# A change to a kernel

A Trainium2 kernel in raw Bass for eight cores. Each change is traced through the code before it is run; then its result is given, and at the end why.

## The inputs

From the reference program:

~~~python
D_MODEL = 1024
BATCH = 16
SEQ = 256
DEPTH = 1
DEC_BATCH = 2
DEC_SEQ = 1024
PAST_LEN = 256
GRID_W = 64
HEAD_DIM = 64
H_A = 8
H_B = 8
KV_B = 2
G_B = H_B // KV_B
W_A = H_A * HEAD_DIM
W_B = H_B * HEAD_DIM
KV_W_B = KV_B * HEAD_DIM
MIX_WIDTH = W_A + W_B
IN_WIDTH = 3 * W_A + W_B + 2 * KV_W_B
NA_ROWS = 8
NA_COLS = 16
SWA_WINDOW = 128
BLOCK = 128
D_FF = 2816
ROPE_THETA = 10000.0
EPS = 1e-6
NEG_INF = -1e30
def setup_inputs(seed: int = 0) -> dict:
    key = jax.random.key(seed)
    ks = jax.random.split(key, 24)
    nrm = lambda k, shape, s: jax.random.normal(k, shape, jnp.float32) * s
    gain = lambda k, shape: 1.0 + 0.01 * jax.random.normal(k, shape, jnp.float32)
    return {
        'x_prompt': nrm(ks[0], (BATCH, SEQ, D_MODEL), 1.0),
        'x_sample': nrm(ks[1], (DEC_BATCH, DEC_SEQ, D_MODEL), 1.0),
        'cache_a_k': nrm(ks[2], (DEC_BATCH, DEPTH, PAST_LEN, H_A, HEAD_DIM), 1.0),
        'cache_a_v': nrm(ks[3], (DEC_BATCH, DEPTH, PAST_LEN, H_A, HEAD_DIM), 1.0),
        'cache_b_k': nrm(ks[4], (DEC_BATCH, DEPTH, PAST_LEN, KV_B, HEAD_DIM), 1.0),
        'cache_b_v': nrm(ks[5], (DEC_BATCH, DEPTH, PAST_LEN, KV_B, HEAD_DIM), 1.0),
        'c': nrm(ks[6], (DEC_BATCH, D_MODEL), 1.0),
        'c_ctx': nrm(ks[7], (D_MODEL,), 1.0),
        'w_mod': nrm(ks[8], (DEPTH, D_MODEL, 6 * D_MODEL), 0.5 * D_MODEL ** -0.5),
        'b_mod': nrm(ks[9], (DEPTH, 6 * D_MODEL), 0.01),
        'g_mix_pre': gain(ks[10], (DEPTH, D_MODEL)),
        'g_mix_post': gain(ks[11], (DEPTH, D_MODEL)),
        'g_ffn_pre': gain(ks[12], (DEPTH, D_MODEL)),
        'g_ffn_post': gain(ks[13], (DEPTH, D_MODEL)),
        'w_in': nrm(ks[14], (DEPTH, D_MODEL, IN_WIDTH), D_MODEL ** -0.5),
        'rpb_a': nrm(ks[15], (DEPTH, H_A, 2 * NA_ROWS - 1, 2 * NA_COLS - 1), 0.1),
        'sink_b': nrm(ks[16], (DEPTH, KV_B, G_B), 0.5),
        'g_grp_a': gain(ks[17], (DEPTH, W_A)),
        'g_grp_b': gain(ks[18], (DEPTH, W_B)),
        'w_out': nrm(ks[19], (DEPTH, MIX_WIDTH, D_MODEL), MIX_WIDTH ** -0.5),
        'w_up': nrm(ks[20], (DEPTH, D_MODEL, 2 * D_FF), D_MODEL ** -0.5),
        'conv_w': nrm(ks[21], (DEPTH, 3, 2 * D_FF), 3 ** -0.5),
        'conv_b': nrm(ks[22], (DEPTH, 2 * D_FF), 0.01),
        'w_down': nrm(ks[23], (DEPTH, D_FF, D_MODEL), D_FF ** -0.5),
    }
~~~

## The kernel

This version passes the check below. Parts that the changes do not touch are left out, as marked.

~~~python
import numpy as np
import concourse.bass as bass
import concourse.mybir as mybir
from concourse.bass_utils import run_bass_kernel_spmd
F32 = mybir.dt.float32
BF16 = mybir.dt.bfloat16
AF = mybir.ActivationFunctionType
ALU = mybir.AluOpType
EPS = 1e-6
NEG = -30000.0
D = 1024
NW = 768
NO = 258
NKB = 514
DFF = 2816
NPAIR = 22
NWU = 14
NH2 = 772
HBW = 1161
SWW = 774
IN_SPECS = [
    ("xp", [512, D]), ("xw", [NW, D]), ("xh", [2, D]),
    ("ckt", [128, 5, 256]), ("cv", [128, 2, 640]),
    ("cst", [128, 304]), ("w_mod", [12, 128, 4096]), ("gateb", [2, 2, 2048]),
    ("w_a", [3, D, 512]), ("w_qb", [D, 512]), ("w_kv", [D, 256]),
    ("w_out", [128, 8 * D]), ("w_up", [NPAIR, 128, 2048]), ("w_down", [11, 128, 2048]),
    ("nabias", [4, 128, 2 * HBW]), ("swmask", [128, SWW]), ("ropeq", [128, 2 * NO]), ("ropek", [128, 2 * NKB]),
    ("ident", [128, 128]),
]
OUT_SPECS = [
# ... lines 31 to 34 left out
class Sem:
    def __init__(self, nc, name, plan):
        self.h = nc.alloc_semaphore(name)
        self.name = name
        self.plan = plan
        self.n = 0
    def tick(self, key, n=1):
        self.n += n
        self.plan[(self.name, key)] = self.n
        return n
    def at(self, key):
        return self.plan[(self.name, key)] if self.plan["full"] else self.plan.get((self.name, key), 1)
class Eng:
    def __init__(self, e):
        self.e = e
        self.seen = {}
    def wait_ge(self, sem, key):
        v = sem.at(key)
        if self.seen.get(sem.name, 0) < v:
            self.e.wait_ge(sem.h, v)
            self.seen[sem.name] = v
class Arena:
    def __init__(self, nc, lo, hi):
        self.nc, self.pos, self.hi = nc, lo, hi
    def take(self, name, shape, dtype, align=32):
        size = int(np.prod(shape[1:])) * mybir.dt.size(dtype)
        t = self.nc.alloc_sbuf_tensor_at(name, list(shape), dtype, offset=self.pos)
        self.pos += (size + align - 1) // align * align
        assert self.pos <= self.hi, (name, self.pos, self.hi)
        return t
def h2col(t):
    return 128 * t + t // 2 + (1 if t >= 4 else 0)
PAIRS_O = [4, 5, 6, 7, 0, 1, 2, 3]
UNITS_O = [(i, part) for i in PAIRS_O for part in (("c0", "c1", "b1", "b2") if i >= 4 else ("c0", "c1", "u1", "u2", "u3"))]
NUP = 16
def oa_segs(part):
    return {
        "c0": (258, [("C", 0, 0, 258, 0)]),
        "c1": (258, [("C", 1, 0, 258, 0)]),
        "u1": (452, [("W", 0, 0, 129, 0), ("W", 1, 0, 257, 129), ("W", 5, 193, 258, 386), ("W", 5, 0, 1, 451)]),
        "u2": (451, [("W", 2, 0, 258, 0), ("W", 4, 65, 258, 258)]),
        "u3": (258, [("W", 3, 0, 258, 0)]),
        "b1": (388, [("B", 0, 0, 129, 0), ("B", 1, 0, 257, 129), ("X", 0, 0, 258, 386)]),
        "b2": (386, [("B", 2, 1, 258, 0), ("B", 3, 129, 258, 257)]),
    }[part]
def unit_of(u):
    return (u // 8, u % 8, None) if u < NUP else (2,) + UNITS_O[u - NUP]
def first_of_pair(u):
    return u < NUP or unit_of(u)[2] == "c0"
def last_of_pair(u):
    return u < NUP or unit_of(u)[2] in ("b2", "u3")
def pair_no(u):
    return u if u < NUP else NUP + PAIRS_O.index(unit_of(u)[1])
def group_no(n):
    return n // 4
def attn(lo, hi):
    out, late = [], []
    for u in range(lo, hi + 2):
        st = []
        if u < hi:
            st.append(("qk", u))
        if u - 2 >= lo:
            st.append(("pv", u - 2))
            if last_of_pair(u - 2):
                n = pair_no(u - 2)
                st.append(("fin", n))
                if n % 4 == 3:
                    late.append((len(out) + 1, ("gn", n // 4)))
        st += [x for k, x in late if k == len(out)]
        out.append(st)
    out.append([x for k, x in late if k == len(out)])
    return out
def schedule():
    s = [("ns", 0), ("ns", 1), ("tp", 0), ("ns", 2), ("tp", 1), ("ns", 3), ("tp", 2), ("tp", 3)]
    s += [("cm", 2), ("cm", 3), ("cm", 0), ("cm", 1), ("mod", 0)]
    s += [("K", t) for t in range(4)] + [("kv", t) for t in range(4)]
    for c in range(4):
        s += [("qa", c), ("KT", c)]
    for k in range(8):
        s += [("ns", 4 + k)] if k < 6 else []
        s += [("V", k) if k < 4 else ("qb", k - 4)]
        s += [("tp", 3 + k)] if 1 <= k < 7 else []
    s += [("mod", 1)]
    wp = [("qaO", c) for c in range(4)] + [("kaW", c, g) for c in range(4) for g in range(2)]
    wp += [("gt", 4), ("gt", 5)]
    wp += [("qbO", c) for c in range(4)] + [("kbW", 0), ("kbW", 1), ("vbW",), ("vx",)] + [("vaW", t) for t in range(6)]
    pa = attn(0, NUP)
    done = 0
    for k, st in enumerate(pa):
        s += st
        upto = (k + 1) * len(wp) // len(pa)
        s += wp[done:upto]
        done = upto
    fill = [[("wo", 0, 0)], [("wo", 0, 1), ("cm", 6)], [("wo", 1, 0), ("ns", 10)], [("wo", 1, 1), ("cm", 7), ("t2", 0)],
            [("wo", 2, 0), ("ns", 11)], [("wo", 2, 1), ("t2", 1), ("cm", 8)], [("cm", 9), ("wo", 3, 0), ("ns", 12)],
            [("wo", 3, 1), ("t2", 2), ("mod2",)]]
    n = 0
    for st in attn(NUP, NUP + len(UNITS_O)):
        for x in st:
            s.append(x)
            if x[0] == "fin":
                s += fill[n]
                n += 1
    s += [("ns", 13), ("gt", 10), ("gt", 11), ("t2", 3), ("m2P",)]
    s += [("wo", 6, 0), ("wo", 6, 1), ("wo", 4, 0), ("wo", 4, 1), ("ns", 14), ("wo", 5, 0), ("wo", 5, 1), ("ns", 15)]
    s += [("up", 0), ("t2", 6), ("up", 1), ("ns", 16), ("t2", 4), ("up", 2), ("t2", 5), ("m2O",)]
    return s
SCHED = schedule()
UP_PP = [3, 0, 1, 2]
def bank_table():
    banks, before, owner = {}, {}, {}
    tn = pn = sn = an = 0
    for st in SCHED:
        k = st[0]
        if k in ("ns", "mod", "mod2", "m2P", "m2O", "fin"):
            continue
        if k == "cm" and st[1] < 4:
            b = (st[1] % 2,)
        elif k in ("tp", "KT"):
            b = (2 + tn % 2,)
            tn += 1
        elif k in ("K", "kv", "qa", "V", "qb"):
            b = (4 + pn % 4,)
            pn += 1
        elif k in ("qk", "gn"):
# ... lines 160 to 182 left out
        before[st] = prev
    return banks, before, owner
BANKS, BEFORE, LAST_OWNER = bank_table()
def evict_table():
    ev, n = {}, 0
    for st in SCHED:
# ... lines 189 to 192 left out
        elif k in ("qaO", "kaW", "vbW", "vx", "vaW"):
# ... lines 194 to 198 left out
EV = evict_table()
ROPES = [st for st in SCHED if st[0] in ("qbO", "kbW")]
Y_OF_NORM = {10: 0, 11: 1, 12: 2, 13: 3, 14: 6, 15: 4, 16: 5}
NORM_OF_Y = {y: i for i, y in Y_OF_NORM.items()}
def emit(nc, plan):
    di = {n: nc.dram_tensor(n, list(sh), F32, kind="ExternalInput") for n, sh in IN_SPECS}
    do = {n: nc.dram_tensor(n, list(sh), F32, kind="ExternalOutput") for n, sh in OUT_SPECS}
    pp = [nc.alloc_psum_tensor("pp%d" % i, [128, 1024], F32) for i in range(4)]
    ps = [pp[i // 2].ap()[:, 512 * (i % 2):512 * (i % 2) + 512] for i in range(8)]
    psb = [pp[i // 2].ap().bitcast(BF16)[:, 1024 * (i % 2):1024 * (i % 2) + 1024] for i in range(8)]
    pe, act, dve, pool, sp = Eng(nc.tensor), Eng(nc.scalar), Eng(nc.vector), Eng(nc.gpsimd), Eng(nc.sync)
    def sem(name):
        return Sem(nc, name, plan)
    pe_tp, pe_cm, pe_pj, pe_qk, pe_pv, pe_gn, pe_wo, pe_up, pe_down = (
        sem("pe_" + x) for x in ("tp", "cm", "pj", "qk", "pv", "gn", "wo", "up", "down"))
    act_norm, act_ev, act_attn, act_y, act_ffn = (sem("act_" + x) for x in ("norm", "ev", "attn", "y", "ffn"))
    dve_norm, dve_ev, dve_attn, dve_y, dve_ffn = (sem("dve_" + x) for x in ("norm", "ev", "attn", "y", "ffn"))
    pool_cast, pool_rope, pool_sq, pool_a = (sem("pool_" + x) for x in ("cast", "rope", "sq", "a"))
    l_id, l_cst, l_rope, l_ckv, l_swm, l_wo, l_wd, l_xh = (sem("l_" + x) for x in ("id", "cst", "rope", "ckv", "swm", "wo", "wd", "xh"))
    l_xp = [sem("l_xp%d" % i) for i in range(4)]
    l_xw = [sem("l_xw%d" % i) for i in range(6)]
    l_wm = [sem("l_wm%d" % i) for i in range(4)]
    l_w = {k: sem("l_w" + k) for k in ("ka", "qa", "va", "kv", "qb")}
# ... lines 222 to 228 left out
    cst = keep.take("cst_s", [128, 304], F32)
# ... lines 230 to 235 left out
    AB = keep.take("AB", [128, 2, 2, 16], F32)
# ... lines 237 to 244 left out
    w_s = {}
    for k in ("qa", "ka"):
        w_s[k] = r1.take("w" + k, [128, 8, 512], BF16)
    w_s["kv"] = r1.take("wkv", [128, 8, 256], BF16)
    for k in ("qb", "va"):
        w_s[k] = r1.take("w" + k, [128, 8, 512], BF16)
    hT_P = r1.take("hT_P", [128, 8, 512], BF16)
    hT_W = r1.take("hT_W", [128, 8, NW], BF16)
# ... lines 253 to 259 left out
    QT_O = q.take("QT_O", [128, 8, NO], BF16)
    KT_W = q.take("KT_W", [128, 4, NW], BF16)
    KB_W = q.take("KB_W", [128, NKB], BF16, 64)
    V_W = q.take("V_W", [128, 6, 512], BF16)
    V_B = q.take("V_B", [128, 512], BF16)
    V_X = q.take("V_X", [128, 128], BF16)
    KT_C = q.take("KT_C", [128, 5, 256], BF16)
    V_C = q.take("V_C", [128, 2, 640], BF16)
# ... lines 268 to 270 left out
    PT = [a.take("PT%d" % i, [128, 2, 512], BF16) for i in range(4)]
    k_lo = a.pos
    OT = [a.take("OT%d" % i, [128, 4, NO], F32) for i in range(2)]
# ... lines 274 to 281 left out
    wm = [a.take("wm%d" % i, [128, 8, 512], BF16) for i in range(2)]
# ... lines 283 to 303 left out
    QT_P = p_.take("QT_P", [128, 8, 512], BF16)
    KT_P = p_.take("KT_P", [128, 5, 512], BF16)
    V_P = p_.take("V_P", [128, 4, 640], BF16)
# ... lines 307 to 311 left out
    HB = [hb_.take("HB%d" % i, [128, 2, HBW], BF16) for i in range(2)]
# ... lines 313 to 317 left out
    SWM = sw_.take("SWM", [128, SWW], BF16)
# ... lines 319 to 333 left out
    def norm_rows(i):
        if i < 4:
            return xP[:, i, :], 128
        if i < 10:
            t = i - 4
            return (xO[:, t - 2, :] if t in (2, 3) else xws[t if t < 2 else t - 2][:]), 128
        return y_rows(Y_OF_NORM[i])[0:2]
    def y_rows(y):
        if y < 4:
            return xP[:, y, :], 128, 0
        if y < 6:
            return xO[:, y - 4, :], 128, 1
        return xH[0:2, :], 2, 1
    wup_v = di["w_up"].ap()
    MOD_SLOT = {2: 0, 3: 1, 0: 2, 1: 3}
    def mod_slot(jc):
        return MOD_SLOT[jc] if jc < 4 else jc % 2
    def tensor_program():
        def bank_free(st):
            for p in BEFORE.get(st, []):
# ... lines 354 to 356 left out
                elif k in ("qbO", "kbW"):
                    pe.wait_ge(dve_ev, p)
                elif k == "qk":
                    pe.wait_ge(act_attn, ("exp", p[1]))
# ... lines 361 to 371 left out
        def transposes(st, i):
            p = norm_rows(i)[1]
            pe.wait_ge(l_id, "all")
            pe.wait_ge(dve_norm, ("xn", i))
            for kc in range(8):
                ins = pe.e.transpose(out=psb[BANKS[st][0]][:, kc * 128:kc * 128 + p], in_=xn[i % 2][0:p, kc * 128:(kc + 1) * 128], identity=identb[0:p, 0:p])
            ins.then_inc(pe_tp.h, pe_tp.tick(st))
        def contract(pb, lhsT, rhs, first=None):
            for kc in range(8):
                if first is not None:
                    pe.wait_ge(first[kc], (first[8], kc))
                ins = pe.e.matmul(pb, lhsT=lhsT(kc), rhs=rhs(kc), start=(kc == 0), stop=(kc == 7))
            return ins
        def project(st):
            k = st[0]
            pb = ps[BANKS[st][0]]
            if k in ("K", "kv", "V", "qa", "qb"):
                piece = {"K": "ka", "kv": "kv", "V": "va", "qa": "qa", "qb": "qb"}[k]
                w = w_s[piece]
                pe.wait_ge(l_w[piece], "all")
                ts = slice(st[1] * 128, (st[1] + 1) * 128)
                if k in ("qa", "qb"):
                    ins = contract(pb[:, 0:512], lambda kc: w[:, kc, ts], lambda kc: hT_P[:, kc, :])
                else:
                    n = 256 if k == "kv" else 512
                    first = [dve_norm] * 8 + ["hP"] if st == ("K", 0) else None
                    ins = contract(pb[:, 0:n], lambda kc: hT_P[:, kc, ts], lambda kc: w[:, kc, 0:n], first)
            elif k == "KT":
                pe.wait_ge(pool_cast, ("kv", st[1]))
                for c in range(5):
                    ins = pe.e.transpose(out=psb[BANKS[st][0]][:, c * 128:(c + 1) * 128], in_=kbf[st[1]][:, c * 128:(c + 1) * 128], identity=identb[:])
            elif k in ("qaO", "qbO"):
                w = w_s[k[0:2]]
                cs = slice(st[1] * 128, (st[1] + 1) * 128)
                first = [act_norm if kc % 2 else dve_norm for kc in range(8)] + ["hW"] if st == ("qaO", 0) else None
                ins = contract(pb[:, 0:NO], lambda kc: w[:, kc, cs], lambda kc: hT_W[:, kc, 255:513], first)
            elif k == "kaW":
                cs, g0 = slice(st[1] * 128, (st[1] + 1) * 128), 384 * st[2]
                ins = contract(pb[:, 0:384], lambda kc: w_s["ka"][:, kc, cs], lambda kc: hT_W[:, kc, g0:g0 + 384])
            elif k == "kbW":
                g0 = 127 + 257 * st[1]
                ins = contract(pb[:, 0:257], lambda kc: w_s["kv"][:, kc, 0:128], lambda kc: hT_W[:, kc, g0:g0 + 257])
# ... lines 414 to 423 left out
        def condition(st):
            jc = st[1]
            pe.wait_ge(act_norm, "sT")
            pe.wait_ge(l_wm[mod_slot(jc)], jc)
            for ct in range(4):
                o = (jc % 2) * 8 + ct * 2
                for kc in range(8):
                    ins = pe.e.matmul(ps[BANKS[st][0]][:, o:o + 2], lhsT=wm[mod_slot(jc)][:, kc, ct * 128:(ct + 1) * 128], rhs=sT[:, kc, :],
                                      start=(kc == 0), stop=(kc == 7))
            ins.then_inc(pe_cm.h, pe_cm.tick(st))
        def gate(st):
            jc = st[1]
            pe.wait_ge(l_wm[mod_slot(jc)], jc)
            for kc in range(8):
                ins = pe.e.matmul(ps[BANKS[st][0]][0:2, :], lhsT=sT[:, kc, :], rhs=wm[mod_slot(jc)][:, kc, :], start=(kc == 0), stop=(kc == 7))
            ins.then_inc(pe_cm.h, pe_cm.tick(st))
# ... lines 440 to 534 left out
        def up_part(u, lo, hi):
            g, gv = u // 2, u % 2
            pu = pp[UP_PP[u % 4]]
            for kc in range(8):
                ins = pe.e.matmul(pu[:, lo:hi], lhsT=wu[g % NWU][:, kc, gv, :], rhs=h2T[:, kc, lo:hi], start=(kc == 0), stop=(kc == 7))
            return ins
        for st in SCHED:
# ... lines 542 to 605 left out
    def y_banks(y):
        if y < 7:
            return [ps[BANKS[("wo", y, hf)][0]] for hf in range(2)]
        b = 2 * UP_PP[(y - 7) % 4]
        return [ps[b], ps[b + 1]]
    def evict(eng, st, scaled, plain):
        k = st[0]
        pb = ps[BANKS[st][0]]
        pbt = psb[BANKS[st][0]]
        if k in ("tp", "t2"):
            eng.wait_ge(pe_tp, st)
        else:
            eng.wait_ge(pe_pj, st)
        if k in ("K", "kv", "V"):
            w = 256 if k == "kv" else 512
            return plain({"K": stg_k, "kv": stg_kv, "V": stg_v}[k][:, st[1], :], pb[:, 0:w])
        if k == "qa":
            return scaled(QT_P[:, st[1], :], pb[:, :])
        if k == "qb":
            return scaled(QT_P[:, 4 + st[1], :], pb[:, :])
        if k == "KT":
            return plain(KT_P[:, :, st[1] * 128:(st[1] + 1) * 128], pbt[:, 0:640].rearrange("p (c n) -> p c n", c=5))
        if k == "tp":
            i = st[1]
            dst, c0 = (hT_P, 128 * i) if i < 4 else (hT_W, 128 * (i - 4))
            return plain(dst[:, :, c0:c0 + 128], pbt[:, :].rearrange("p (c n) -> p c n", c=8))
        if k == "t2":
            src = pbt[:, :].rearrange("p (c n) -> p c n", c=8)
            if st[1] == 6:
                return plain(h2T[:, :, 514:NH2:257], src[:, :, 0:2])
            c0 = h2col(st[1])
            return plain(h2T[:, :, c0:c0 + 128], src)
        if k == "qaO":
            return scaled(QT_O[:, st[1], :], pb[:, 0:NO])
        if k == "kaW":
            return plain(KT_W[:, st[1], 384 * st[2]:384 * st[2] + 384], pb[:, 0:384])
        if k == "vaW":
            return plain(V_W[:, st[1], :], pb[:, :])
        if k == "vbW":
            return plain(V_B[:], pb[:, :])
        return plain(V_X[0:2, :], pb[0:2, 0:128])
    def scalar_program():
        def scaled(o, i):
            return act.e.activation(out=o, in_=i, func=AF.Copy, scale=0.125)
        def plain(o, i):
            return act.e.activation(out=o, in_=i, func=AF.Copy)
        def norm_stats(i):
            rows_, p = norm_rows(i)
            sm = smN[0:p, i % 4, :]
            if i < 4:
                act.wait_ge(l_xp[i], "in")
            elif i < 10:
                act.wait_ge(l_xw[i - 4], "in")
            else:
                act.wait_ge(dve_y, ("x", Y_OF_NORM[i], 1))
            if i >= 4:
                act.wait_ge(dve_norm, ("xn", i - 4))
            if i < 10:
                act.e.activation(out=junk[0:p, :], in_=rows_, func=AF.Square, accum_out=sm[:, 0:1]).then_inc(act_norm.h, act_norm.tick(("ssq", i)))
                act.wait_ge(dve_norm, "eps")
                act.wait_ge(act_norm, ("ssq", i))
            else:
                act.wait_ge(dve_norm, ("ssq", i))
            act.e.activation(out=sm[:, 1:2], in_=sm[:, 0:1], func=AF.Ln, scale=1.0 / D, bias=epsb[0:p, 0:1]).then_inc(act_norm.h, act_norm.tick(("ln", i)))
            act.wait_ge(act_norm, ("ln", i))
            act.e.activation(out=sm[:, 1:2], in_=sm[:, 1:2], func=AF.Exp, scale=-0.5).then_inc(act_norm.h, act_norm.tick(("rstd", i)))
        def post_stats(y, hf, pe_sem, junk_):
            _, p, _ = y_rows(y) if y < 7 else (None, 128, None)
# ... lines 674 to 682 left out
            act.wait_ge(act_y, ("ysq", y, 1))
            act.e.activation(out=sm[:, 3:4], in_=sm[:, 1:2], func=AF.Ln, scale=1.0 / D, bias=sm[:, 2:3]).then_inc(act_y.h, act_y.tick(("yln", y)))
            act.wait_ge(act_y, ("yln", y))
            act.e.activation(out=sm[:, 3:4], in_=sm[:, 3:4], func=AF.Exp, scale=-0.5).then_inc(act_y.h, act_y.tick(("yrs", y)))
        act.wait_ge(l_cst, "all")
        act.e.activation(out=sT[:], in_=condT, func=AF.Silu).then_inc(act_norm.h, act_norm.tick("sT"))
        act.e.activation(out=esT[:], in_=sinkT, func=AF.Exp).then_inc(act_norm.h, act_norm.tick("es"))
        for st in SCHED:
            k = st[0]
            if st == ("K", 0):
                act.wait_ge(l_w["ka"], "all")
                for t in range(6):
                    act.e.dma_start(out=xO[:, t - 2, :] if t in (2, 3) else xws[t if t < 2 else t - 2][:],
                                    in_=di["xw"].ap()[t * 128:(t + 1) * 128, :]).then_inc(l_xw[t].h, l_xw[t].tick("in", 16))
            if k == "ns":
                norm_stats(st[1])
            elif EV.get(st) == "act":
                evict(act, st, scaled, plain).then_inc(act_ev.h, act_ev.tick(st))
            elif k == "mod" and st[1] == 1:
                act.wait_ge(dve_norm, "AB0")
                for t in range(4, 10):
                    act.wait_ge(act_ev if EV[("tp", t)] == "act" else dve_ev, ("tp", t))
                for kc in range(1, 8, 2):
                    act.e.activation(out=hT_W[:, kc, :], in_=hT_W[:, kc, :], func=AF.Identity, bias=AB[:, 0, 1, 2 * kc + 1:2 * kc + 2],
                                     scale=AB[:, 0, 0, 2 * kc + 1:2 * kc + 2]).then_inc(act_norm.h, act_norm.tick(("hW", kc)))
            elif k == "qk":
                u = st[1]
                width = 512 if u < NUP else oa_segs(unit_of(u)[2])[0]
# ... lines 711 to 713 left out
                src = pp[BANKS[st][0] // 2].ap().rearrange("p (h n) -> p h n", h=2)[:, :, 0:width]
                act.e.activation(out=PT[u % 4][:, :, 0:width], in_=src, func=AF.Exp).then_inc(act_attn.h, act_attn.tick(("exp", u)))
            elif k == "fin":
                n = st[1]
# ... lines 718 to 721 left out
                else:
                    act.wait_ge(pe_pv, max(u for u in range(NUP, NUP + len(UNITS_O)) if pair_no(u) == n))
                    sums = ps[5][:, 0:NO]
                w = 256 if n < NUP else NO
                R = Rb[n % 2][:, 0:w]
# ... lines 727 to 748 left out
        for g in range(NPAIR):
            for gv in range(2):
# ... lines 751 to 754 left out
                act.e.activation(out=ta[g % 2][gv][:], in_=pp[UP_PP[u % 4]][:, 0:NH2], func=AF.Identity, bias=cbT[:, ch:ch + 1],
                                 scale=cwT[:, ch, 1:2]).then_inc(act_ffn.h, act_ffn.tick(("mid", u)))
            act.wait_ge(dve_ffn, ("taps", 2 * g))
            act.e.activation(out=ta[g % 2][0][:], in_=ta[g % 2][0][:], func=AF.Silu).then_inc(act_ffn.h, act_ffn.tick(("silu", g)))
        for d in range(6):
            for hf in range(2):
                post_stats(7 + d, hf, pe_down, fyjunk)
    PRIOR = {4: 0, 5: 1, 6: 2, 7: 3, 8: 4, 9: 5, 10: 6, 11: 7, 12: 8}
    def vector_program():
        def scaled(o, i):
            return dve.e.tensor_scalar_mul(out=o, in0=i, scalar1=0.125)
        def plain(o, i):
            return dve.e.tensor_copy(out=o, in_=i)
        def norm_scale(i):
            rows_, p = norm_rows(i)
            if i >= 10:
                dve.wait_ge(pool_rope, "end")
                dve.wait_ge(dve_y, ("x", Y_OF_NORM[i], 1))
                dve.wait_ge(act_norm, ("rstd", i - 4))
                dve.e.scalar_tensor_tensor(out=junk[0:p, :], in0=rows_, scalar=1.0, in1=rows_, op0=ALU.mult, op1=ALU.mult,
                                           accum_out=smN[0:p, i % 4, 0:1]).then_inc(dve_norm.h, dve_norm.tick(("ssq", i)))
            dve.wait_ge(act_norm, ("rstd", i))
            if i >= 2:
                dve.wait_ge(pe_tp, ("tp", i - 2) if i - 2 < 10 else ("t2", Y_OF_NORM[i - 2]))
            dve.e.tensor_scalar_mul(out=xn[i % 2][0:p, :], in0=rows_, scalar1=smN[0:p, i % 4, 1:2]).then_inc(dve_norm.h, dve_norm.tick(("xn", i)))
        def modulate(dst, w, kc, rr):
            return dve.e.tensor_scalar(out=dst, in0=dst, scalar1=AB[:, w, 0, 2 * kc + rr:2 * kc + rr + 1],
                                       scalar2=AB[:, w, 1, 2 * kc + rr:2 * kc + rr + 1], op0=ALU.mult, op1=ALU.add)
        def scales(w):
            dve.wait_ge(dve_norm, ("cm", 6 * w + 3))
            dve.e.scalar_tensor_tensor(out=AB[:, w, 0, :], in0=AB[:, w, 0, :], scalar=1.0, in1=gcol[:, w, :],
                                       op0=ALU.add, op1=ALU.mult).then_inc(dve_norm.h, dve_norm.tick("AB%d" % w))
        def post_norm(y, hf, yt):
            rows_, p, rr = y_rows(y) if y < 7 else (y_rows(y - 7)[0], 128, 0 if y < 11 else 1)
# ... lines 789 to 813 left out
        for st in SCHED:
# ... lines 815 to 817 left out
            elif EV.get(st) == "dve":
                if k == "vx":
                    dve.wait_ge(dve_norm, "eps")
                evict(dve, st, scaled, plain).then_inc(dve_ev.h, dve_ev.tick(st))
            elif k == "cm":
                jc = st[1]
                w, ab = jc // 6, 0 if jc % 6 >= 2 else 1
                o = (jc % 2) * 8
                dve.wait_ge(l_cst, "all")
                dve.wait_ge(pe_cm, st)
                dve.e.tensor_tensor(out=AB[:, w, ab, o:o + 8], in0=ps[BANKS[st][0]][:, o:o + 8], in1=bcol[:, w, ab, o:o + 8],
# ... lines 829 to 831 left out
            elif k == "mod":
                if st[1] == 0:
                    dve.wait_ge(dve_norm, ("cm", 1))
                    dve.wait_ge(dve_norm, "AB0")
                    for t in range(4):
                        dve.wait_ge(act_ev if EV[("tp", t)] == "act" else dve_ev, ("tp", t))
                    for kc in range(8):
                        modulate(hT_P[:, kc, :], 0, kc, 0).then_inc(dve_norm.h, dve_norm.tick(("hP", kc)))
                else:
                    for t in range(4, 10):
                        dve.wait_ge(act_ev if EV[("tp", t)] == "act" else dve_ev, ("tp", t))
                    for kc in range(0, 8, 2):
                        modulate(hT_W[:, kc, :], 0, kc, 1).then_inc(dve_norm.h, dve_norm.tick(("hW", kc)))
            elif k == "gt":
                jc = st[1]
                w, hf = jc // 6, jc % 2
                dve.wait_ge(l_bg[w], "all")
                dve.wait_ge(pe_cm, st)
                dve.e.tensor_tensor(out=bg[w][:, hf, 0, :], in0=ps[BANKS[st][0]][0:2, :], in1=bg[w][:, hf, 0, :],
                                    op=ALU.add).then_inc(dve_norm.h, dve_norm.tick(st))
                dve.wait_ge(dve_norm, st)
                dve.e.tensor_tensor(out=bg[w][:, hf, 0, :], in0=bg[w][:, hf, 0, :], in1=bg[w][:, hf, 1, :],
                                    op=ALU.mult).then_inc(dve_norm.h, dve_norm.tick(("gate", jc)))
            elif k in ("qbO", "kbW"):
                r = ROPES.index(st)
                w = NO if k == "qbO" else 257
                t0, t1 = rtmp[2 * (r % 2)][:, 0:w], rtmp[2 * (r % 2) + 1][:, 0:w]
                pb = ps[BANKS[st][0]][:, 0:w]
                dve.wait_ge(l_rope, "all")
                if r == 0:
                    dve.wait_ge(s_kv, "all")
                    dve.wait_ge(pool_cast, ("kv", 3))
                if r >= 2:
                    dve.wait_ge(pool_rope, r - 2)
# ... lines 866 to 930 left out
    def gpsimd_program():
        def load_mod(jc):
            slot = mod_slot(jc)
            pool.e.dma_start(out=wm[slot][:].rearrange("p k n -> p (k n)"), in_=di["w_mod"].ap()[jc]).then_inc(l_wm[slot].h, l_wm[slot].tick(jc, 16))
        def load_w(k, src):
            pool.e.dma_start(out=w_s[k][:], in_=src.rearrange("(k p) n -> p k n", p=128)).then_inc(l_w[k].h, l_w[k].tick("all", 16))
        def load_hb(i):
            pool.e.dma_start(out=HB[i % 2][:].rearrange("p h n -> p (h n)"), in_=di["nabias"].ap()[i]).then_inc(l_hb[i % 2].h, l_hb[i % 2].tick(i, 16))
        def load_up(g):
            pool.e.dma_start(out=wu[g % NWU][:].rearrange("p k v n -> p (k v n)"), in_=wup_v[g]).then_inc(l_wu[g % NWU].h, l_wu[g % NWU].tick(g, 16))
        def load_down(k):
            pool.e.dma_start(out=wd[:, 2 * k:2 * k + 2, :].rearrange("p g n -> p (g n)"), in_=di["w_down"].ap()[k]).then_inc(l_wd.h, l_wd.tick("all", 16))
        pool.e.dma_start(out=identb[:], in_=di["ident"].ap()).then_inc(l_id.h, l_id.tick("all", 16))
        for jc in (2, 3, 0, 1):
            load_mod(jc)
        load_w("ka", di["w_a"].ap()[0])
        load_w("kv", di["w_kv"].ap())
        load_w("qa", di["w_a"].ap()[1])
        load_w("va", di["w_a"].ap()[2])
        load_w("qb", di["w_qb"].ap())
        pool.e.dma_start(out=KT_C[:].rearrange("p c n -> p (c n)"), in_=di["ckt"].ap().rearrange("p c n -> p (c n)")).then_inc(l_ckv.h, l_ckv.tick("k", 16))
        pool.e.dma_start(out=V_C[:].rearrange("p c n -> p (c n)"), in_=di["cv"].ap().rearrange("p c n -> p (c n)")).then_inc(l_ckv.h, l_ckv.tick("all", 16))
        pool.wait_ge(pe_cm, ("cm", 2))
        load_mod(4)
        pool.wait_ge(pe_cm, ("cm", 3))
        load_mod(5)
        nwu = 0
        for st in SCHED:
            k = st[0]
            if k in ("K", "kv", "V"):
                t = st[1]
                src = {"K": stg_k, "kv": stg_kv, "V": stg_v}[k][:, t, :]
                pool.wait_ge(act_ev if EV[st] == "act" else dve_ev, st)
                if k == "K":
                    ins = pool.e.tensor_copy(out=kbf[t][:, 0:512], in_=src)
                elif k == "V":
                    ins = pool.e.tensor_copy(out=V_P[:, t, 0:512], in_=src)
                else:
                    pool.e.tensor_copy(out=V_P[:, t, 512:640], in_=src[:, 128:256])
                    ins = pool.e.tensor_copy(out=kbf[t][:, 512:640], in_=src[:, 0:128])
                ins.then_inc(pool_cast.h, pool_cast.tick(st))
            elif st == ("kaW", 3, 1):
                pool.wait_ge(pe_pj, st)
                pool.e.dma_start(out=wo[:].rearrange("p c n -> p (c n)"), in_=di["w_out"].ap()).then_inc(l_wo.h, l_wo.tick("all", 16))
                pool.wait_ge(pe_pj, ("KT", 3))
                pool.e.dma_start(out=SWM[:], in_=di["swmask"].ap()).then_inc(l_swm.h, l_swm.tick("all", 16))
            elif k == "gt" and st[1] < 6 or k == "cm" and st[1] >= 6:
                pool.wait_ge(pe_cm, st)
                load_mod(st[1] + 2)
            elif k in ("qbO", "kbW"):
# ... lines 981 to 984 left out
                dst = QT_O[:, 4 + st[1], :] if k == "qbO" else KB_W[:, 257 * st[1]:257 * st[1] + 257]
                pool.wait_ge(l_rope, "all")
                pool.wait_ge(dve_ev, st)
                pool.e.tensor_tensor(out=t1, in0=t1, in1=table, op=ALU.mult).then_inc(pool_rope.h, pool_rope.tick(("sin", r)))
                pool.wait_ge(pool_rope, ("sin", r))
# ... lines 990 to 1027 left out
    LAST_PROJ = [st for st in SCHED if st[0] in ("qaO", "kaW", "qbO", "kbW", "vbW", "vx", "vaW")][-1]
    def sync_program():
        def load_x(dst, src, sem_):
            sp.e.dma_start(out=dst, in_=src).then_inc(sem_.h, sem_.tick("in", 16))
        sp.e.dma_start(out=cst[:], in_=di["cst"].ap()).then_inc(l_cst.h, l_cst.tick("all", 16))
        for t in range(4):
            load_x(xP[:, t, :], di["xp"].ap()[t * 128:(t + 1) * 128, :], l_xp[t])
        sp.e.dma_start(out=bg[0][:].rearrange("r h b n -> r (h b n)"), in_=di["gateb"].ap()[0]).then_inc(l_bg[0].h, l_bg[0].tick("all", 16))
        load_x(xH[:], di["xh"].ap(), l_xh)
        for st in SCHED:
            k = st[0]
            if k in ("K", "kv", "V"):
                ts = slice(st[1] * 128, (st[1] + 1) * 128)
                sp.wait_ge(act_ev if EV[st] == "act" else dve_ev, st)
                if k == "kv":
                    sp.e.dma_start(out=do["nbk"].ap()[ts, :], in_=stg_kv[:, st[1], 0:128]).then_inc(s_kv.h, s_kv.tick((st, "k"), 16))
                    sp.e.dma_start(out=do["nbv"].ap()[ts, :], in_=stg_kv[:, st[1], 128:256]).then_inc(s_kv.h, s_kv.tick("all", 16))
                elif k == "K":
                    sp.e.dma_start(out=do["nak"].ap()[ts, :], in_=stg_k[:, st[1], :]).then_inc(s_k.h, s_k.tick("all", 16))
                else:
                    sp.e.dma_start(out=do["nav"].ap()[ts, :], in_=stg_v[:, st[1], :]).then_inc(s_v.h, s_v.tick("all", 16))
            elif st == ("mod", 1):
                sp.wait_ge(pe_tp, ("tp", 9))
                sp.wait_ge(act_norm, ("ssq", 9))
                sp.e.dma_start(out=rope_q[:].rearrange("p t n -> p (t n)"), in_=di["ropeq"].ap()).then_inc(l_rope.h, l_rope.tick("q", 16))
                sp.e.dma_start(out=rope_k[:].rearrange("p t n -> p (t n)"), in_=di["ropek"].ap()).then_inc(l_rope.h, l_rope.tick("all", 16))
            elif k == "gt":
                w, hf = st[1] // 6, st[1] % 2
                if w == 1:
                    for y in (6, 4, 5):
                        sp.wait_ge(dve_y, ("yst", y))
                sp.wait_ge(dve_norm, ("gate", st[1]))
                for rr in range(2):
                    src = bass.AP(bg[w], rr * 2048 + hf * 1024, [[2048, 1], [0, 128], [1, 512]])
                    sp.e.dma_start(out=Gbc[:, rr, hf * 512:(hf + 1) * 512], in_=src).then_inc(l_gate[w].h, l_gate[w].tick("all", 16))
            elif st == ("qk", NUP + len(UNITS_O) - 1):
                sp.wait_ge(pe_qk, st[1])
                sp.e.dma_start(out=bg[1][:].rearrange("r h b n -> r (h b n)"), in_=di["gateb"].ap()[1]).then_inc(l_bg[1].h, l_bg[1].tick("all", 16))
        for d in range(6):
            x_ap = y_rows(d)[0]
            dst = do["y_p"].ap()[d * 128:(d + 1) * 128, :] if d < 4 else do["y_s"].ap()[(d - 4) * 128:(d - 3) * 128, :]
            for hf in range(2):
                sl = slice(hf * 512, (hf + 1) * 512)
                sp.wait_ge(dve_y, ("x", 7 + d, hf))
                sp.e.dma_start(out=dst[:, sl], in_=x_ap[:, sl]).then_inc(s_y.h, s_y.tick(d, 16))
        sp.wait_ge(s_y, 5)
# ... lines 1074 to 1078 left out
def build_program():
    plan = {"full": False}
    emit(bass.Bass("TRN2", target_bir_lowering=False), plan)
    plan["full"] = True
    nc = bass.Bass("TRN2", target_bir_lowering=False)
    emit(nc, plan)
    return nc
def _window(j):
    if j in (1, 2):
        rows = [4 * j - 4 + k for k in range(12)]
    elif j == 0:
        rows = [4, 5, 6, 7, 0, 1, 2, 3, 4, 5, 6, 7]
    else:
        rows = [8, 9, 10, 11, 12, 13, 14, 15, 8, 9, 10, 11]
    win = np.concatenate([64 * r + np.arange(64) for r in rows])
    if j >= 2:
        win[752:768] = 64 * (4 * j - 5) + np.arange(48, 64)
    return win
# ... lines 1097 to 1100 left out
    done = np.zeros((NO, 1024), bool)
# ... lines 1102 to 1133 left out
def _rope(pos):
    inv = (1.0 / (10000.0 ** (np.arange(16, dtype=np.float32) / 16))).astype(np.float32)
    cos = np.zeros((64, len(pos)), np.float32)
    sin = np.zeros((64, len(pos)), np.float32)
    for d in range(64):
        ang = ((pos // 64 if d < 32 else pos % 64).astype(np.float32) * inv[d % 16]).astype(np.float32)
        cos[d] = np.cos(ang)
        sin[d] = np.sin(ang) * (-1.0 if d % 32 < 16 else 1.0)
    return np.stack([np.concatenate([cos, cos], 0), np.concatenate([sin, sin], 0)], 1)
_CACHE = {}
def kernel(x_prompt, x_sample, cache_a_k, cache_a_v, cache_b_k, cache_b_v, c, c_ctx,
# ... lines 1145 to 1164 left out
    gpost = [f(g_mix_post[0]), f(g_ffn_post[0])]
    gateb = np.stack([np.stack([bm[2 + 3 * w].reshape(2, 512), gpost[w].reshape(2, 512)], 1).reshape(2048) for w in range(2)])
    shared = {
        "w_mod": f(f(w_mod[0]).reshape(8, 128, 12, 512).transpose(2, 1, 0, 3).reshape(12, 128, 4096)),
        "gateb": f(np.stack([gateb, gateb], 1)),
        "w_a": f(np.stack([w_in[:, 512:1024], w_in[:, 0:512], w_in[:, 1024:1536]])),
        "w_qb": f(w_in[:, 1536:2048][:, order]),
# ... lines 1172 to 1179 left out
    for core in range(8):
# ... lines 1181 to 1191 left out
        bias = np.full((8, 128, HBW), NEG, np.float32)
# ... lines 1193 to 1210 left out
    R = res.results
# ... lines 1212 to 1220 left out
~~~

## The check

Each version is built for the chip and then run in the instruction-level simulator with its race detector on. The run must end, and the outputs must be finite and agree with the reference within bounds. A version can fail by a data race, a semaphore race, a deadlock, NaN or inf, wrong values, a read of memory that it has not written, or a refusal by the build. The simulator fills memory that was never written with NaN and refuses most reads of bytes that still belong to an earlier tile.

## Change 1, to the kernel above

~~~diff
--- before.py
+++ after.py
@@ -21,7 +21,7 @@
 IN_SPECS = [
     ("xp", [512, D]), ("xw", [NW, D]), ("xh", [2, D]),
     ("ckt", [128, 5, 256]), ("cv", [128, 2, 640]),
-    ("cst", [128, 304]), ("w_mod", [12, 128, 4096]), ("gateb", [2, 2, 2048]),
+    ("cst", [128, 304]), ("w_mod", [D, 6 * D]), ("gateb", [2, 2, 2048]),
     ("w_a", [3, D, 512]), ("w_qb", [D, 512]), ("w_kv", [D, 256]),
     ("w_out", [128, 8 * D]), ("w_up", [NPAIR, 128, 2048]), ("w_down", [11, 128, 2048]),
     ("nabias", [4, 128, 2 * HBW]), ("swmask", [128, SWW]), ("ropeq", [128, 2 * NO]), ("ropek", [128, 2 * NKB]),
@@ -106,25 +106,25 @@
     return out
 def schedule():
     s = [("ns", 0), ("ns", 1), ("tp", 0), ("ns", 2), ("tp", 1), ("ns", 3), ("tp", 2), ("tp", 3)]
-    s += [("cm", 2), ("cm", 3), ("cm", 0), ("cm", 1), ("mod", 0)]
-    s += [("K", t) for t in range(4)] + [("kv", t) for t in range(4)]
+    s += [("cm", 2), ("cm", 3), ("cm", 0), ("cm", 1), ("mod", 0, 0)]
+    s += [("kv", t) for t in range(4)] + [("K", t) for t in range(4)]
     for c in range(4):
         s += [("qa", c), ("KT", c)]
-    for k in range(8):
-        s += [("ns", 4 + k)] if k < 6 else []
-        s += [("V", k) if k < 4 else ("qb", k - 4)]
-        s += [("tp", 3 + k)] if 1 <= k < 7 else []
-    s += [("mod", 1)]
-    wp = [("qaO", c) for c in range(4)] + [("kaW", c, g) for c in range(4) for g in range(2)]
-    wp += [("gt", 4), ("gt", 5)]
-    wp += [("qbO", c) for c in range(4)] + [("kbW", 0), ("kbW", 1), ("vbW",), ("vx",)] + [("vaW", t) for t in range(6)]
+    s += [("V", t) for t in range(4)] + [("qb", 0), ("qb", 1), ("qb", 2), ("ns", 4), ("qb", 3), ("ns", 5), ("tp", 4)]
+    wp = [("kaW", c, 0) for c in range(4)] + [("kaW", c, 1) for c in range(4)] + [("qaO", c) for c in range(4)]
+    wp += [("gt", 4), ("gt", 5)] + [("vaW", t) for t in range(6)]
+    wp += [("qbO", c) for c in range(4)] + [("kbW", 0), ("kbW", 1), ("vbW",), ("vx",)]
+    rows_in = [[("ns", 6), ("tp", 5)], [("ns", 7), ("tp", 6), ("mod", 1, 0)], [("ns", 8), ("tp", 7)], [("ns", 9), ("tp", 8)], [("tp", 9), ("mod", 1, 1)]]
     pa = attn(0, NUP)
     done = 0
     for k, st in enumerate(pa):
         s += st
-        upto = (k + 1) * len(wp) // len(pa)
-        s += wp[done:upto]
-        done = upto
+        if k < len(rows_in):
+            s += rows_in[k]
+        if k >= 3:
+            upto = (k - 2) * len(wp) // (len(pa) - 3)
+            s += wp[done:upto]
+            done = upto
     fill = [[("wo", 0, 0)], [("wo", 0, 1), ("cm", 6)], [("wo", 1, 0), ("ns", 10)], [("wo", 1, 1), ("cm", 7), ("t2", 0)],
             [("wo", 2, 0), ("ns", 11)], [("wo", 2, 1), ("t2", 1), ("cm", 8)], [("cm", 9), ("wo", 3, 0), ("ns", 12)],
             [("wo", 3, 1), ("t2", 2), ("mod2",)]]
@@ -150,7 +150,7 @@
             continue
         if k == "cm" and st[1] < 4:
             b = (st[1] % 2,)
-        elif k in ("tp", "KT"):
+        elif k == "KT" or k == "tp" and st[1] < 4:
             b = (2 + tn % 2,)
             tn += 1
         elif k in ("K", "kv", "qa", "V", "qb"):
@@ -345,6 +345,7 @@
             return xO[:, y - 4, :], 128, 1
         return xH[0:2, :], 2, 1
     wup_v = di["w_up"].ap()
+    wmod_v = di["w_mod"].ap().rearrange("(k p) n -> p k n", p=128)
     MOD_SLOT = {2: 0, 3: 1, 0: 2, 1: 3}
     def mod_slot(jc):
         return MOD_SLOT[jc] if jc < 4 else jc % 2
@@ -394,7 +395,7 @@
                     ins = contract(pb[:, 0:512], lambda kc: w[:, kc, ts], lambda kc: hT_P[:, kc, :])
                 else:
                     n = 256 if k == "kv" else 512
-                    first = [dve_norm] * 8 + ["hP"] if st == ("K", 0) else None
+                    first = [dve_norm] * 8 + ["hP"] if st == ("kv", 0) else None
                     ins = contract(pb[:, 0:n], lambda kc: hT_P[:, kc, ts], lambda kc: w[:, kc, 0:n], first)
             elif k == "KT":
                 pe.wait_ge(pool_cast, ("kv", st[1]))
@@ -403,11 +404,11 @@
             elif k in ("qaO", "qbO"):
                 w = w_s[k[0:2]]
                 cs = slice(st[1] * 128, (st[1] + 1) * 128)
-                first = [act_norm if kc % 2 else dve_norm for kc in range(8)] + ["hW"] if st == ("qaO", 0) else None
-                ins = contract(pb[:, 0:NO], lambda kc: w[:, kc, cs], lambda kc: hT_W[:, kc, 255:513], first)
+                ins = contract(pb[:, 0:NO], lambda kc: w[:, kc, cs], lambda kc: hT_W[:, kc, 255:513])
             elif k == "kaW":
                 cs, g0 = slice(st[1] * 128, (st[1] + 1) * 128), 384 * st[2]
-                ins = contract(pb[:, 0:384], lambda kc: w_s["ka"][:, kc, cs], lambda kc: hT_W[:, kc, g0:g0 + 384])
+                first = [dve_norm] * 8 + ["hW%d" % st[2]] if st[1] == 0 else None
+                ins = contract(pb[:, 0:384], lambda kc: w_s["ka"][:, kc, cs], lambda kc: hT_W[:, kc, g0:g0 + 384], first)
             elif k == "kbW":
                 g0 = 127 + 257 * st[1]
                 ins = contract(pb[:, 0:257], lambda kc: w_s["kv"][:, kc, 0:128], lambda kc: hT_W[:, kc, g0:g0 + 257])
@@ -660,7 +661,7 @@
                 act.wait_ge(dve_y, ("x", Y_OF_NORM[i], 1))
             if i >= 4:
                 act.wait_ge(dve_norm, ("xn", i - 4))
-            if i < 10:
+            if i < 4:
                 act.e.activation(out=junk[0:p, :], in_=rows_, func=AF.Square, accum_out=sm[:, 0:1]).then_inc(act_norm.h, act_norm.tick(("ssq", i)))
                 act.wait_ge(dve_norm, "eps")
                 act.wait_ge(act_norm, ("ssq", i))
@@ -689,8 +690,8 @@
         act.e.activation(out=esT[:], in_=sinkT, func=AF.Exp).then_inc(act_norm.h, act_norm.tick("es"))
         for st in SCHED:
             k = st[0]
-            if st == ("K", 0):
-                act.wait_ge(l_w["ka"], "all")
+            if st == ("V", 0):
+                act.wait_ge(l_w["va"], "all")
                 for t in range(6):
                     act.e.dma_start(out=xO[:, t - 2, :] if t in (2, 3) else xws[t if t < 2 else t - 2][:],
                                     in_=di["xw"].ap()[t * 128:(t + 1) * 128, :]).then_inc(l_xw[t].h, l_xw[t].tick("in", 16))
@@ -698,13 +699,6 @@
                 norm_stats(st[1])
             elif EV.get(st) == "act":
                 evict(act, st, scaled, plain).then_inc(act_ev.h, act_ev.tick(st))
-            elif k == "mod" and st[1] == 1:
-                act.wait_ge(dve_norm, "AB0")
-                for t in range(4, 10):
-                    act.wait_ge(act_ev if EV[("tp", t)] == "act" else dve_ev, ("tp", t))
-                for kc in range(1, 8, 2):
-                    act.e.activation(out=hT_W[:, kc, :], in_=hT_W[:, kc, :], func=AF.Identity, bias=AB[:, 0, 1, 2 * kc + 1:2 * kc + 2],
-                                     scale=AB[:, 0, 0, 2 * kc + 1:2 * kc + 2]).then_inc(act_norm.h, act_norm.tick(("hW", kc)))
             elif k == "qk":
                 u = st[1]
                 width = 512 if u < NUP else oa_segs(unit_of(u)[2])[0]
@@ -770,7 +764,11 @@
             if i >= 10:
                 dve.wait_ge(pool_rope, "end")
                 dve.wait_ge(dve_y, ("x", Y_OF_NORM[i], 1))
-                dve.wait_ge(act_norm, ("rstd", i - 4))
+            if not (i < 4):
+                if i < 10:
+                    dve.wait_ge(l_xw[i - 4], "in")
+                if i >= 4:
+                    dve.wait_ge(act_norm, ("rstd", i - 4))
                 dve.e.scalar_tensor_tensor(out=junk[0:p, :], in0=rows_, scalar=1.0, in1=rows_, op0=ALU.mult, op1=ALU.mult,
                                            accum_out=smN[0:p, i % 4, 0:1]).then_inc(dve_norm.h, dve_norm.tick(("ssq", i)))
             dve.wait_ge(act_norm, ("rstd", i))
@@ -838,10 +836,11 @@
                     for kc in range(8):
                         modulate(hT_P[:, kc, :], 0, kc, 0).then_inc(dve_norm.h, dve_norm.tick(("hP", kc)))
                 else:
-                    for t in range(4, 10):
+                    g = st[2]
+                    for t in range(4 + 3 * g, 7 + 3 * g):
                         dve.wait_ge(act_ev if EV[("tp", t)] == "act" else dve_ev, ("tp", t))
-                    for kc in range(0, 8, 2):
-                        modulate(hT_W[:, kc, :], 0, kc, 1).then_inc(dve_norm.h, dve_norm.tick(("hW", kc)))
+                    for kc in range(8):
+                        modulate(hT_W[:, kc, 384 * g:384 * g + 384], 0, kc, 1).then_inc(dve_norm.h, dve_norm.tick(("hW%d" % g, kc)))
             elif k == "gt":
                 jc = st[1]
                 w, hf = jc // 6, jc % 2
@@ -931,7 +930,7 @@
     def gpsimd_program():
         def load_mod(jc):
             slot = mod_slot(jc)
-            pool.e.dma_start(out=wm[slot][:].rearrange("p k n -> p (k n)"), in_=di["w_mod"].ap()[jc]).then_inc(l_wm[slot].h, l_wm[slot].tick(jc, 16))
+            pool.e.dma_start(out=wm[slot][:], in_=wmod_v[:, :, jc * 512:(jc + 1) * 512]).then_inc(l_wm[slot].h, l_wm[slot].tick(jc, 16))
         def load_w(k, src):
             pool.e.dma_start(out=w_s[k][:], in_=src.rearrange("(k p) n -> p k n", p=128)).then_inc(l_w[k].h, l_w[k].tick("all", 16))
         def load_hb(i):
@@ -943,8 +942,8 @@
         pool.e.dma_start(out=identb[:], in_=di["ident"].ap()).then_inc(l_id.h, l_id.tick("all", 16))
         for jc in (2, 3, 0, 1):
             load_mod(jc)
+        load_w("kv", di["w_kv"].ap())
         load_w("ka", di["w_a"].ap()[0])
-        load_w("kv", di["w_kv"].ap())
         load_w("qa", di["w_a"].ap()[1])
         load_w("va", di["w_a"].ap()[2])
         load_w("qb", di["w_qb"].ap())
@@ -969,7 +968,7 @@
                     pool.e.tensor_copy(out=V_P[:, t, 512:640], in_=src[:, 128:256])
                     ins = pool.e.tensor_copy(out=kbf[t][:, 512:640], in_=src[:, 0:128])
                 ins.then_inc(pool_cast.h, pool_cast.tick(st))
-            elif st == ("kaW", 3, 1):
+            elif st == ("qaO", 3):
                 pool.wait_ge(pe_pj, st)
                 pool.e.dma_start(out=wo[:].rearrange("p c n -> p (c n)"), in_=di["w_out"].ap()).then_inc(l_wo.h, l_wo.tick("all", 16))
                 pool.wait_ge(pe_pj, ("KT", 3))
@@ -1046,9 +1045,9 @@
                     sp.e.dma_start(out=do["nak"].ap()[ts, :], in_=stg_k[:, st[1], :]).then_inc(s_k.h, s_k.tick("all", 16))
                 else:
                     sp.e.dma_start(out=do["nav"].ap()[ts, :], in_=stg_v[:, st[1], :]).then_inc(s_v.h, s_v.tick("all", 16))
-            elif st == ("mod", 1):
+            elif st == ("mod", 1, 1):
                 sp.wait_ge(pe_tp, ("tp", 9))
-                sp.wait_ge(act_norm, ("ssq", 9))
+                sp.wait_ge(dve_norm, ("ssq", 9))
                 sp.e.dma_start(out=rope_q[:].rearrange("p t n -> p (t n)"), in_=di["ropeq"].ap()).then_inc(l_rope.h, l_rope.tick("q", 16))
                 sp.e.dma_start(out=rope_k[:].rearrange("p t n -> p (t n)"), in_=di["ropek"].ap()).then_inc(l_rope.h, l_rope.tick("all", 16))
             elif k == "gt":
@@ -1165,7 +1164,7 @@
     gpost = [f(g_mix_post[0]), f(g_ffn_post[0])]
     gateb = np.stack([np.stack([bm[2 + 3 * w].reshape(2, 512), gpost[w].reshape(2, 512)], 1).reshape(2048) for w in range(2)])
     shared = {
-        "w_mod": f(f(w_mod[0]).reshape(8, 128, 12, 512).transpose(2, 1, 0, 3).reshape(12, 128, 4096)),
+        "w_mod": f(w_mod[0]),
         "gateb": f(np.stack([gateb, gateb], 1)),
         "w_a": f(np.stack([w_in[:, 512:1024], w_in[:, 0:512], w_in[:, 1024:1536]])),
         "w_qb": f(w_in[:, 1536:2048][:, order]),
~~~

### Trace

1. Hunks in order.
- `IN_SPECS`: `w_mod` becomes `[D, 6 * D]`.
- `schedule()`: `mod` steps gain a third index; all `kv` steps now come before the `K` steps; `ns`/`tp` 4 to 9 move to the end of the prompt projections and into `attn(0, NUP)`; `wp` is reordered and starts at k = 3.
- `bank_table`: `tp` 4 and above no longer takes banks 2/3.
- `wmod_v`: new DRAM view, read by `load_mod`.
- `project`: the `first` waits move from `K` 0 to `kv` 0 and from `qaO` 0 to `kaW` (0, g), on `hW0`/`hW1`.
- `norm_stats`/`norm_scale`: the sum of squares for i = 4..9 moves from ACT to DVE (`junk`, `smN`).
- The `xw` loads move to `("V", 0)`; the ACT half of `mod` 1 is removed, and DVE does all 8 chunks in two halves.
- GpSimd: `kv` weights load before `ka`; the `wo` load hangs on `("qaO", 3)`.
- SP: the rope loads wait on `dve_norm` `("ssq", 9)`.
- Host: `w_mod` is passed in its natural layout.

2. `w_mod`. The old layout [jc, p, k, n] came from row k*128 + p, column jc*512 + n. The view `"(k p) n -> p k n"` sliced at `jc * 512` gives the same element at [p, k, n], shape [128, 8, 512], equal to `wm[slot]`. The fp32 to bf16 cast stays on the GpSimd queue, where the Trainium skill places casting DMAs. Columns reach 12 * 512 = 6144 = 6 * D. Values match.

3. `kv` before `K`, modulated input. `kv` 0 is the first reader of `hT_P`, and its `first` waits on `("hP", kc)` for all eight chunks. PE then issues the rest, and its observed count is already past them. `kv` 0 also waits `l_w["kv"]`, `K` waits `l_w["ka"]`; both loads still exist. That side is ordered.

4. `kv` before `K`, the casts. GpSimd walks SCHED: for `kv` t it writes `kbf[t][:, 512:640]`, for `K` t it writes `kbf[t][:, 0:512]`, each ending in `ins.then_inc(pool_cast.h, pool_cast.tick(st))`. Old values: K 0..3 gave 1..4, kv 0..3 gave 5..8. New values: kv 0..3 give 1..4, K 0..3 give 5..8.
The reader is `pe.wait_ge(pool_cast, ("kv", st[1]))`, followed by transposes of `kbf[st[1]][:, c * 128:(c + 1) * 128]` for c in 0..4, that is, all 640 columns. It is unchanged. Formerly KT 0 waited for 5, which covered all four K casts. Now KT 0 waits for 1, KT 1 for 2, KT 3 for 4, while the cast of columns 0:512 completes at 5, 6 and 8 for those three.
Question: does another wait order PE behind the K cast?

5. Candidate orderings for step 4.
- Banks: kv 0..3 take 4..7, K 0..3 take 4..7, qa 0 takes bank 4 again. What must precede qa 0 is the eviction of K 0 into `stg_k`, on ACT or DVE; GpSimd waits on that same eviction before casting. Eviction is upstream of the cast, so it does not imply it.
- KT 0 takes bank 2 (tp 0..3 used 2, 3, 2, 3), whose previous owner is tp 2, with nothing after K. KT 2 follows KT 0 there.
- `l_w["qa"]` is incremented by a DMA issued before GpSimd enters its SCHED loop, so it says nothing about casts inside the loop.
- Part of `bank_free` is not printed; its role is the bank's prior owners, none of which is a cast.
No printed chain runs from the K cast to KT.
Timing: PE has K 1..3 and qa 0 between K 0 and KT 0, so the cast probably lands first in simulated time. The bytes may then be right, yet the write on GpSimd and the read on PE stay unordered. If the cast were late, `kbf` would be unwritten there.

6. Moved sums of squares. DVE writes `smN[0:p, i % 4, 0:1]` after `("rstd", i - 4)` on ACT. For i = 4, `junk` was last written by ACT `ssq` 3; DVE has already passed `("rstd", 3)` inside `norm_scale(3)`, which follows it. ACT then waits `dve_norm` `("ssq", i)` before the Ln. Input rows: DVE waits `l_xw[i - 4]`. Covered.

7. `xn` slots. ns 6 waits `("tp", 4)` and ns 9 waits `("tp", 7)`; each of those comes earlier in SCHED (tp 4 before attention, tp 7 at k = 2, ns 9 at k = 3). No cycle there.

8. `hT_W`. `len(pa)` is 19 and `wp` has 28 entries; k = 3 emits 1, k = 4 up to 3, k = 5 up to 5. `("kaW", 0, 0)` comes at k = 3, after `mod` (1, 0) at k = 1. `("kaW", 0, 1)` is index 4, emitted at k = 5, after `mod` (1, 1) at k = 4. qaO reads 255:513, both halves, behind both waits on PE's own queue. The halves wait tp 4..6 and tp 7..9, at columns 0:384 and 384:768. Since DVE now does odd chunks too, losing the ACT part drops only its own `AB0` and `tp` waits; DVE waits `AB0` at `mod` 0.

9. Banks of tp 4..9. The branch that now catches them lies in the left-out part of `bank_table`; also, whether `xws` or `junk` share bytes with attention buffers is left out. Neither can be decided.

10. Other reads of the reordered semaphore. DVE's `pool_cast` `("kv", 3)` wait before `rtmp` still covers the casts out of `stg_kv`. The `wo` load follows `("qaO", 3)`, by which point the kaW steps, all earlier in `wp`, have incremented `pe_pj` too. SP's rope load waits tp 9 and `ssq` 9 from the engine that now writes it.

11. Weighing. The schedule swap inverted the `pool_cast` numbering while KT's wait kept its key, so all four KT steps read `kbf[t][:, 0:512]` with no ordering after the GpSimd writes. The missing edge exists on every schedule, even where timing gives right numbers, and it sits before attention and any open question of step 9. The forecast is a data race on `kbf` between GpSimd and PE.

Verdict before the run: it fails with a data race (chance of passing: 4 in 100).

### Result

The version failed with a data race.

~~~text
RaceCondition: Single-core race (core 0)
READ(kbf0_127) without proper synchronization with prior op WRITE(kbf0_127) which is Pool instruction #27, but this READ is only synchronized with Pool instructions through #20.
Prior Instruction I-4367 :  PL TensorCopy out=[dt.bfloat16@kbf0_127_set:[[640, 128], [1, 512]]] in=[dt.float32@stg_k_112_set:[[2048, 128], [1, 512]]]  update:S[pool_cast]++1
Current Instruction I-409 :  PE Matmult out=[dt.bfloat16@pp1_set:[[2048, 128], [1, 128]]] in=[dt.bfloat16@identb_44_set:[[128, 128], [1, 128]], dt.bfloat16@kbf0_127_set:[[640, 128], [1, 128]]] start_tensor_calc=True stop_tensor_calc=True is_transpose=True tile_size=(128, 128) tile_position=(0, 0) 
~~~

## Trying a fix

Step 4 found this fault. PE's read of `kbf0` is synchronized through Pool #20, the last `kv` 0 cast; the `K` 0 cast is Pool #27, six `kv` casts later. `KT` t must wait for `("K", t)`, whose count now includes every `kv` cast.

~~~diff
--- before.py
+++ after.py
@@ -399,5 +399,5 @@
                     ins = contract(pb[:, 0:n], lambda kc: hT_P[:, kc, ts], lambda kc: w[:, kc, 0:n], first)
             elif k == "KT":
-                pe.wait_ge(pool_cast, ("kv", st[1]))
+                pe.wait_ge(pool_cast, ("K", st[1]))
                 for c in range(5):
                     ins = pe.e.transpose(out=psb[BANKS[st][0]][:, c * 128:(c + 1) * 128], in_=kbf[st[1]][:, c * 128:(c + 1) * 128], identity=identb[:])
~~~

`KT` 0 to 3 now wait for 5 to 8, which cover both casts into each `kbf[t]`. GpSimd reaches those counts from the evictions of `K` alone, so no cycle arises. The `("kv", 3)` wait of DVE still covers the casts from `stg_kv`. The remaining risk is a second fault hidden behind this early one: the banks of `tp` 4 to 9, or the bytes of `junk` and `xws` during attention, rest on left-out lines. A pass is more likely than not. Chance of passing: 77 in 100.

The patched version passed the check.

The run confirms that the `("K", t)` waits close the missing edge; the patched version was not run on a chip. The patch cures the fault and gives up no part of the change and no overlap that was safe. "From the evictions of `K` alone" is false: GpSimd also waits on `("cm", 2)`, `("cm", 3)` and the `kv` evictions, all still free of a cycle. The risk over banks, `junk` and `xws` was a guess at left-out lines.

## Why change 1 failed

The deciding rule comes from the code's own numbering, `self.plan[(self.name, key)] = self.n`: a wait for a key covers only the increments up to that key's place in the order of the ticks. Before the change all the `K` steps ticked ahead of the `kv` steps, so one `kv` key also covered the `K` casts.

A chip could be harmed: the Trainium skill's architecture page says that engines run in parallel and order only through semaphores. Whether the cast would really be late there was not tested.

The trace in hindsight. Step 4 decided it, with the recounted `pool_cast` values; step 5 then looked for another order and found none in the printed lines.

Step 5 touched `bank_free`, partly left out. Step 9 rested on left-out lines (the bank branch for `tp` 4 to 9, and the bytes of `xws` and `junk`). The patched version keeps those lines and raises no report on them in the simulator, which settles nothing about the chip. The trace named no second fault.

To carry over. When a change reorders steps that share one counting semaphore, recompute the value of every unchanged wait on it, and list all the writes that the wait used to cover through the old order.
